# A change to a kernel

A Trainium2 kernel in raw Bass for eight cores. Each change is traced through the code before it is run; then its result is given, and at the end why.

## The inputs

From the reference program:

~~~python
D_MODEL = 2048
BATCH = 1
SEQ = 512
DEPTH = 1
D_MIX = D_MODEL
D_ATTN = D_MIX // 2
D_CONV = D_MIX - D_ATTN
ATTN_HEAD_DIM = 64
ATTN_VALUE_DIM = 2 * ATTN_HEAD_DIM
N_ATTN_HEADS = D_ATTN // ATTN_VALUE_DIM
QK_COLS = N_ATTN_HEADS * 2 * ATTN_HEAD_DIM
V_COLS = N_ATTN_HEADS * ATTN_VALUE_DIM
GLU_COLS = 2 * D_CONV
D_IN_PROJ = 2 * QK_COLS + V_COLS + GLU_COLS
CONV_WIDTH = 31
QUERY_BLOCK = 128
REL_BUCKETS = 32
REL_MAX_EXACT = REL_BUCKETS // 2
REL_MAX_DISTANCE = 128
PEER_HEADS = 8
PEER_N_KEYS = 128
PEER_N_EXPERTS = PEER_N_KEYS * PEER_N_KEYS
PEER_KEY_DIM = 256
PEER_HALF_DIM = PEER_KEY_DIM // 2
PEER_TOPK = 16
PEER_TOKEN_BLOCK = 128
LN_EPS = 1e-5
DEEPNORM_ALPHA = (2.0 * DEPTH) ** 0.25
DEEPNORM_BETA = (8.0 * DEPTH) ** -0.25
kernel_name = "hybrid_diffattn_conformer_peer_deepnorm"
_drawn_inputs = setup_inputs
def setup_inputs(seed: int = 0) -> dict:
    key = jax.random.key(seed)
    ks = jax.random.split(key, 24)
    f32 = jnp.float32
    nrm = lambda k, shape: jax.random.normal(k, shape, f32)
    L = DEPTH
    return {
        "x": nrm(ks[0], (BATCH, SEQ, D_MODEL)),
        "w_in": nrm(ks[1], (L, D_MODEL, D_IN_PROJ)) * D_MODEL ** -0.5,
        "b_glu": 0.02 * nrm(ks[2], (L, GLU_COLS)),
        "conv_w": nrm(ks[3], (L, CONV_WIDTH, D_CONV)) * CONV_WIDTH ** -0.5,
        "conv_b": 0.02 * nrm(ks[4], (L, D_CONV)),
        "conv_ln_g": 1.0 + 0.02 * nrm(ks[5], (L, D_CONV)),
        "conv_ln_b": 0.02 * nrm(ks[6], (L, D_CONV)),
        "lambda_q1": 0.1 * nrm(ks[7], (L, ATTN_HEAD_DIM)),
        "lambda_k1": 0.1 * nrm(ks[8], (L, ATTN_HEAD_DIM)),
        "lambda_q2": 0.1 * nrm(ks[9], (L, ATTN_HEAD_DIM)),
        "lambda_k2": 0.1 * nrm(ks[10], (L, ATTN_HEAD_DIM)),
        "subln_g": 1.0 + 0.02 * nrm(ks[11], (L, ATTN_VALUE_DIM)),
        "rel_bias": 0.1 * nrm(ks[12], (REL_BUCKETS, N_ATTN_HEADS)),
        "w_out": nrm(ks[13], (L, D_MIX, D_MODEL)) * (D_MIX ** -0.5) * DEEPNORM_BETA,
        "ln1_g": 1.0 + 0.02 * nrm(ks[14], (L, D_MODEL)),
        "ln1_b": 0.02 * nrm(ks[15], (L, D_MODEL)),
        "peer_wq": nrm(ks[16], (L, D_MODEL, PEER_HEADS * PEER_KEY_DIM)) * D_MODEL ** -0.5,
        "peer_keys": nrm(ks[17], (L, PEER_HEADS, 2, PEER_N_KEYS, PEER_HALF_DIM)) * PEER_HALF_DIM ** -0.5,
        "peer_u": nrm(ks[18], (L, PEER_N_EXPERTS, D_MODEL)) * D_MODEL ** -0.5,
        "peer_v": nrm(ks[19], (L, PEER_N_EXPERTS, D_MODEL)) * DEEPNORM_BETA,
        "ln2_g": 1.0 + 0.02 * nrm(ks[20], (L, D_MODEL)),
        "ln2_b": 0.02 * nrm(ks[21], (L, D_MODEL)),
    }
def setup_inputs(seed=0):
    import zlib
    import numpy as np
    out = dict(_drawn_inputs(seed))
    spreads = {}
    factors = {'b_glu': 2.91,
     'conv_ln_g': 2.832,
     'conv_ln_b': 3.117,
     'lambda_q2': 3.453,
     'lambda_k2': 5.172,
     'ln2_g': 8.247,
     'ln2_b': 7.945,
     'lambda_q1': 3.561,
     'lambda_k1': 4.627,
     'subln_g': 2.932}
    for name, (base, spread) in spreads.items():
        noise = np.random.default_rng([zlib.crc32(name.encode()), seed]).standard_normal(out[name].shape)
        drawn = base * np.exp(spread * noise) if base else spread * noise
        out[name] = __import__('jax').numpy.asarray(drawn.astype(out[name].dtype))
    for name, factor in factors.items():
        out[name] = (out[name] * factor).astype(out[name].dtype)
    return out
~~~

## The kernel

This version passes the check below. Parts that the changes do not touch are left out, as marked.

~~~python
import math
from contextlib import ExitStack
import numpy as np
import concourse.bass as bass
from concourse import mybir
from concourse.alu_op_type import AluOpType as ALU
F32 = mybir.dt.float32
F32R = mybir.dt.float32r
U32 = mybir.dt.uint32
ACT = mybir.ActivationFunctionType
AX_X = mybir.AxisListType.X
CORES = 8
P = 128
T = 512
OWN = T // CORES
D = 2048
KT = D // P
CB = 512
HEADS = 8
DH = 64
DC = 1024
CT = DC // P
TAPS = 31
HALO = TAPS - 1
CONV_T = HALO + OWN
CH_PAR = TAPS + 5
BUCKETS = 32
MAX_EXACT = BUCKETS // 2
MAX_DISTANCE = 128
PH = 8
NK = 128
TOPK = 16
EPS = 1e-5
ALPHA = 2.0 ** 0.25
LAMBDA_INIT = 0.8 - 0.6 * math.exp(-0.3 * 0)
MASKED = -1.0e30
TAKEN = -3.0e38
QK_COLS = HEADS * 2 * DH
V_COL0 = 2 * QK_COLS
GLU_COL0 = V_COL0 + HEADS * 2 * DH
BV = OWN - 1 + T
LN_DVE = 3
LK, UK = 4, 2
RAW_SLOTS = 6
HI_SLOTS = 6
KEY_SLOTS = 4
SLOT_BYTES = LK * 512 * 4
ROOMS = RAW_SLOTS + KEY_SLOTS + 4
BLOCK_UNITS = KT // UK
LOADS = ("KGGGGG" * 2 + "KGGGGGG" + "K" + "Q" * 8 + "KKKK" + "OOOO" + "XOXOXX"
         + "V" * 8 + "OO" + "A" * 8 + "W" * 16)
UNITS = len(LOADS) * LK // UK
def at(kind, n):
    return 2 * [l for l, k in enumerate(LOADS) if k == kind][n // 2] + n % 2
def unit(u):
    return LOADS[u // 2], 2 * LOADS[:u // 2].count(LOADS[u // 2]) + u % 2
U_WQ = at("W", 0)
WIDE = [u for u in range(UNITS) if unit(u)[0] in "GKX"]
def wide_before(u):
    return sum(w < u for w in WIDE)
PRODUCTS = ((0, 0), (0, 1), (1, 0))
K_BANKS = (0, 1, 2, 3)
GLU_BANKS = (4, 5, 4, 5)
GLU_T_BANKS = (6, 7)
Q_BANKS = (4, 5)
QT_BANKS = (6, 4)
CONV_BANK, LOGIT_BANK, TURN_BANK = 4, 6, 7
PX_BANKS = (0, 1)
PV_BANKS = (6, 7, 0, 1)
AT_BANK = 6
ACC = (5, 4, 3, 2)
X1_BANKS = (6, 7, 0, 1)
QP_BANKS = (0, 1)
SC_BANKS = (6, 7)
TAIL = 96
REST = T - TAIL
PARTS = ((0, 2), (2, 4), (4, 8), (8, 12), (12, 16))
PART_AT = {("K", 0): 0, ("K", 1): 1, ("G", 2): 2, ("G", 4): 3, ("G", 6): 4, ("K", 2): 2, ("K", 4): 3, ("K", 6): 4}
SLOTS = 4 * TOPK
SPREADS = 8
ROUTE_AFTER = {1: 8, 2: 14, 3: 22}
GATES_LATER = 3
FIRST_ROWS = 4
FIRST_LATE = U_WQ + 12
# ... lines 85 to 97 left out
FREE_AT = ([-1] * RAW_SLOTS + [at("K", KT - 1)] * KEY_SLOTS
           + [at("O", 0), at("O", 3), at("O", 7), at("V", KT - 1)])
def load_slots():
    free = list(FREE_AT)
    slots = []
    for l in range(UNITS // 2):
        slots.append(min(range(ROOMS), key=lambda s: free[s]))
        free[slots[-1]] = 2 * l + 1
    before = [max((k for k in range(l) if slots[k] == slots[l]), default=None) for l in range(len(slots))]
    return slots, before
# ... lines 108 to 115 left out
    def __init__(self, eng, sem):
        self.eng, self.sem, self.total = eng, sem, 0
    def __call__(self, ins):
        self.total += 1
        return ins.then_inc(self.sem, 1)
    def wait(self, behind=0):
        if self.total > behind:
            self.eng.wait_ge(self.sem, self.total - behind)
def layer(nc, x_tailT, x_restT, x_loads, x_own, par, lam_rows, weights, rel_bias_t,
          gb_first, keys_t, peer_u, peer_v, gb_second, out):
    bias_rows = nc.dram_tensor("bias_rows", [HEADS, BV], F32, kind="Internal")
    BASE, END = 16512, 229344
    top = [BASE]
    def place(name, shape, dt, at=None):
        size = (int(np.prod(shape[1:])) * 4 + 31) // 32 * 32
        if at is None:
            at = top[0]
            top[0] += size
        assert at + size <= END, (name, at + size - END)
        return nc.alloc_sbuf_tensor_at(name, shape, dt, offset=at), at, at + size
    def fixed(name, shape, dt):
        return place(name, shape, dt)[0]
    actT, ACTT = place("actT", [P, KT, 2, T], F32R)[:2]
    RAW = place("rows", [P, RAW_SLOTS, LK, CB], F32)[1]
    hi, HI, HI_END = place("hi", [P, HI_SLOTS, UK, CB], F32R)
# ... lines 141 to 147 left out
    PR_END = top[0]
    ex, EX, EX_END = place("ex", [P, 2, T], F32)
    bias_t, BIAS, BIAS_END = place("bias_t", [P, 2, T], F32)
    qblk, QBLK = place("qblk", [P, HEADS, 2 * OWN], F32)[:2]
    x_tail, X_TAIL = place("x_tail", [P, KT, TAIL], F32)[:2]
    mixT = place("mixT", [P, KT, OWN], F32, X_TAIL)[0]
    x1T = place("x1T", [P, KT, OWN], F32, HI + 2 * 2 * D * 2)[0]
    conv_in, CONV_IN, _ = place("conv_in", [P, CT, CONV_T], F32)
# ... lines 156 to 163 left out
    alpha_id = fixed("alpha_id", [OWN, P], F32)
    ones = fixed("ones", [P, P], F32)
    pair_sum = fixed("pair_sum", [P, OWN], F32)
    jmat = fixed("jmat", [P, 2, OWN], F32)
    iota_top = fixed("iota_top", [P, TOPK], F32)
    conv_mu, e_ = place("conv_mu", [P, OWN], F32, MISC + CB * 4)[0::2]
    conv_std, e_ = place("conv_std", [P, OWN], F32, e_)[0::2]
# ... lines 171 to 176 left out
    ln_stats = fixed("ln_stats", [OWN, 4, 6], F32)
    ln_mv = fixed("ln_mv", [OWN, 2], F32)
    ln_rstd = fixed("ln_rstd", [OWN, 1], F32)
    ln_shift = fixed("ln_shift", [OWN, 1], F32)
    x_rest, e_ = place("x_rest", [P, KT, REST], F32, KT_AT)[0::2]
    assert e_ <= PT_END
    rel_t, e_ = place("rel_t", [HEADS, BUCKETS], F32, EX)[0::2]
    bv, e_ = place("bv", [HEADS, BV], F32, e_)[0::2]
    lam_in, e_ = place("lam_in", [P, 4, DH], F32, e_)[0::2]
    lam_pr, e_ = place("lam_pr", [P, 2, DH], F32, e_)[0::2]
    lam_s, e_ = place("lam_s", [P, 2], F32, e_)[0::2]
    neg_lam, e_ = place("neg_lam", [P, 1], F32, e_)[0::2]
# ... lines 189 to 195 left out
    x1, e_ = place("x1", [P, D], F32, KT_AT + SLOT_BYTES)[0::2]
    assert e_ <= PT
    keysT, LATER = place("keysT", [P, 2 * PH, NK], F32, PX + SLOT_BYTES)[0::2]
    gb1 = place("gb1", [OWN, 2, D], F32, PT)[0]
# ... lines 200 to 202 left out
    qpT, e_ = place("qpT", [P, 2, 4, OWN], F32, LATER)[0::2]
    sc2, e_ = place("sc2", [P, 2, NK], F32, e_)[0::2]
    cand, e_ = place("cand", [P, 1, TOPK * TOPK], F32, e_)[0::2]
    cand2, e_ = place("cand2", [P, 1, TOPK * TOPK], F32, e_)[0::2]
    spread, e_ = place("spread", [P, SPREADS, OWN], F32, e_)[0::2]
    assert e_ <= LOW_END
    sq_junk = place("sq_junk", [P, HEADS // 2, P], F32, LOW_END)[0]
    qs2, e_ = place("qs2", [P, 2, CB], F32, LOW_END)[0::2]
    top_v, e_ = place("top_v", [P, 2, TOPK], F32, e_)[0::2]
    top_i, e_ = place("top_i", [P, 2, TOPK], U32, e_)[0::2]
    top_f, e_ = place("top_f", [P, 2, TOPK], F32, e_)[0::2]
    best_v, e_ = place("best_v", [P, 1, TOPK], F32, e_)[0::2]
    best_c, e_ = place("best_c", [P, 1, TOPK], U32, e_)[0::2]
    pick_u, e_ = place("pick_u", [P, 2, TOPK], U32, e_)[0::2]
    pick_f, e_ = place("pick_f", [P, 2, TOPK], F32, e_)[0::2]
    ij, e_ = place("ij", [P, 2, TOPK], F32, e_)[0::2]
    name_f, e_ = place("name_f", [P, TOPK], F32, e_)[0::2]
    gate, e_ = place("gate", [P, SLOTS], F32, e_)[0::2]
    gsum, e_ = place("gsum", [P, 2], F32, e_)[0::2]
    idx, e_ = place("idx", [P, SLOTS], U32, e_)[0::2]
    dots, e_ = place("dots", [P, SLOTS], F32, e_)[0::2]
    gelu, e_ = place("gelu", [P, SLOTS], F32, e_)[0::2]
    assert e_ <= PX_END
    gb2, e_ = place("gb2", [OWN, 2, D], F32, HI)[0::2]
    assert e_ <= HI_END
    slot_of, load_before = load_slots()
    ring = sorted(range(ROOMS), key=lambda s: max(l for l in range(UNITS // 2) if slot_of[l] == s))
    u_slots, v_slots = ring[0:1] + ring[2:5], ring[1:2] + ring[5:]
    def row_buffer(s):
        return raw[s][:, :, :].rearrange("p j c -> p (j c)")
    ctx = ExitStack()
    with ctx:
        psum = ctx.enter_context(nc.psum_tensor("psum", [P, 8, CB], F32))
        def sem(name):
            return ctx.enter_context(nc.semaphore(name))
# ... lines 238 to 260 left out
        at_rec, map_w, p_ps, p_hi, p_lo = sem("at_rec"), sem("map_w"), sem("p_ps"), sem("p_hi"), sem("p_lo")
# ... lines 262 to 264 left out
        own_in, gb1_in, gb2_in, keys_in = sem("own_in"), sem("gb1_in"), sem("gb2_in"), sem("keys_in")
        low_ok, res_step, ln_stat = sem("low_ok"), sem("res_step"), sem("ln_stat")
        ln_mvs, ln_std, ln_r, ln_c, ln_y, ln_z, ln_zg, ln_yp = (sem(n) for n in (
            "ln_mvs", "ln_std", "ln_r", "ln_c", "ln_y", "ln_z", "ln_zg", "ln_yp"))
# ... lines 269 to 272 left out
        v_in = [sem(f"v_in{s}") for s in range(len(v_slots))]
        dot_ok, gelu_ok, spread_ok, v_used = (sem(n) for n in ("dot_ok", "gelu_ok", "spread_ok", "v_used"))
        alpha_ok, sum_ok, y_out = sem("alpha_ok"), sem("sum_ok"), sem("y_out")
        PARAMS = 3 * 16
        def wait_low(eng, u):
            eng.wait_ge(unit_lo, wide_before(u) + 1)
        def wait_normed(eng, which, c):
            if c < LN_DVE:
                eng.wait_ge(ln_y, which * LN_DVE + c + 1)
            else:
                eng.wait_ge(ln_yp, which + 1)
        def unit_rows(u, slots):
            l, k0 = u * UK // LK, u * UK % LK
            return slots[slot_of[l]][:, k0:k0 + UK, :]
        def unit_raw(u):
            return unit_rows(u, raw)
        def unit_low(u):
            return unit_rows(u, raw_low)
        block = ctx.enter_context(nc.Block())
        @block.sync
        def _(sp):
            def source(l):
                if LOADS[l] == "X":
                    return x_loads[LOADS[:l].count("X")]
                return weights[l - LOADS[:l].count("X")]
            def load(l):
                s = slot_of[l]
                if load_before[l] is not None:
                    sp.wait_ge(unit_used, 2 * load_before[l] + 2)
                elif homes[s] == MISC:
                    sp.wait_ge(cl_mul, 1)
                elif homes[s] == EX:
                    sp.wait_ge(p_ps, HEADS)
                elif s >= RAW_SLOTS:
                    sp.wait_ge(unit_used, FREE_AT[s] + 1)
                sp.dma_start(row_buffer(s), source(l)).then_inc(raw_in[s], 16)
            def load_x(i, dst, src, arrived):
                k0, k1 = PARTS[i]
                sp.dma_start(dst[:, k0:k1, :], src[:, k0:k1, :]).then_inc(arrived[i], 16)
            def load_window(u):
                window_parts(u, lambda i: load_x(i, x_tail, x_tailT, tail_in),
                             lambda i: load_x(i, x_rest, x_restT, rest_in))
            for n in range(2):
                load_window(n)
                half = slice(n * UK * CB, (n + 1) * UK * CB)
                sp.dma_start(row_buffer(slot_of[0])[:, half], source(0)[:, half]).then_inc((first_in, raw_in[slot_of[0]])[n], 16)
            for l in range(1, UNITS // 2):
                load_window(2 * l)
                load(l)
            sp.wait_ge(unit_used, UNITS)
            sp.dma_start(gb2[:, :, :], gb_second).then_inc(gb2_in, 16)
            for c in range(4):
                wait_normed(sp, 1, c)
                sp.dma_start(out[:, c * CB:(c + 1) * CB], x1[0:OWN, c * CB:(c + 1) * CB]).then_inc(y_out, 16)
            sp.wait_ge(y_out, 4 * 16)
        @block.gpsimd
        def _(pool):
            nc.gpsimd.memset(ident[:, :], 0.0).then_inc(consts, 1)
            nc.gpsimd.memset(ones[:, :], 1.0).then_inc(consts, 1)
            nc.gpsimd.memset(pair_sum[:, :], 0.0).then_inc(consts, 1)
            nc.gpsimd.iota(iota_top[:, :], pattern=[[1, TOPK]], base=0, channel_multiplier=0,
                           allow_small_or_imprecise_dtypes=True).then_inc(consts, 1)
            nc.gpsimd.memset(qblk[:, :, :], 0.0).then_inc(q_zero, 1)
            pool.wait_ge(consts, 4)
            nc.gpsimd.affine_select(out=ident[:, :], in_=ident[:, :], compare_op=ALU.not_equal, fill=1.0,
                                    base=0, pattern=[[-1, P]], channel_multiplier=1).then_inc(consts, 1)
            for half in range(2):
                nc.gpsimd.affine_select(out=pair_sum[:, :], in_=pair_sum[:, :], compare_op=ALU.not_equal, fill=1.0,
                                        base=-half * OWN, pattern=[[-1, OWN]], channel_multiplier=1).then_inc(consts, 1)
                pool.wait_ge(consts, 6 + half)
            def mask_bias(h):
                pool.wait_ge(bias_in[h % 2], 32 * (h // 2 + 1))
                b = bias_t[:, h % 2, :]
                nc.gpsimd.tensor_tensor(b, b, pad_s, ALU.add).then_inc(bias_ok, 1)
            def gamma_beta(which, gb, gb_sem):
                pool.wait_ge(gb_sem, 16)
                pool.wait_ge(ln_z, which + 1)
                a = x1[0:OWN, LN_DVE * CB:D]
                nc.gpsimd.tensor_tensor(a, a, gb[:, 0, LN_DVE * CB:D], ALU.mult).then_inc(ln_zg, 1)
                pool.wait_ge(ln_zg, which + 1)
                nc.gpsimd.tensor_tensor(a, a, gb[:, 1, LN_DVE * CB:D], ALU.add).then_inc(ln_yp, 1)
            def gather(table, slots, arrived, j):
                s = j % len(slots)
                if j < len(slots):
                    pool.wait_ge(unit_used, 2 * max(l for l in range(UNITS // 2) if slot_of[l] == slots[s]) + 2)
                nc.gpsimd.indirect_dma_start(row_buffer(slots[s]), None, table[0],
                                             bass.IndirectOffsetOnAxis(idx[:, j:j + 1], 0)).then_inc(arrived[s], 16)
            def gather_u(j):
                if j % TOPK == 0 and j or j == 1:
                    pool.wait_ge(idx_ok, j // TOPK + 1)
                if j >= len(u_slots):
                    pool.wait_ge(dot_ok, j - len(u_slots) + 1)
                gather(peer_u, u_slots, u_in, j)
            def gather_v(j):
                if j >= len(v_slots):
                    pool.wait_ge(v_used, j - len(v_slots) + 1)
                gather(peer_v, v_slots, v_in, j)
            pool.wait_ge(par_in, PARAMS)
            for h in range(HEADS):
                mask_bias(h)
            gamma_beta(0, gb1, gb1_in)
            pool.wait_ge(idx_first, 1)
            gather_u(0)
            gather_v(0)
            for j in range(1, FIRST_ROWS):
                gather_u(j)
            u, v = FIRST_ROWS, 1
            while v < SLOTS:
                if u < SLOTS:
                    gather_u(u)
                    u += 1
                ready = u - 1 if u < SLOTS else SLOTS
                for _ in range(min(2, ready - v)):
                    gather_v(v)
                    v += 1
            gamma_beta(1, gb2, gb2_in)
        @block.scalar
        def _(act):
            def high(u):
                l = u * UK // LK
                if u == 0:
                    act.wait_ge(first_in, 16)
                else:
                    act.wait_ge(raw_in[slot_of[l]], 16 * slot_of[:l + 1].count(slot_of[l]))
                n = wide_before(u)
                if n >= HI_SLOTS:
                    act.wait_ge(unit_used, WIDE[n - HI_SLOTS] + 1)
                nc.scalar.activation(hi[:, n % HI_SLOTS, :, :], unit_raw(u), ACT.Copy).then_inc(unit_hi, 1)
# ... lines 401 to 430 left out
            def conv_mean():
                act.wait_ge(cl_sum, 1)
                nc.scalar.activation(conv_mu[:, :], psum[:, CONV_BANK, 0:OWN], ACT.Copy, scale=1.0 / DC).then_inc(cl_mu, 1)
            def conv_squares():
                act.wait_ge(cl_sub, 1)
                nc.scalar.activation(conv_sq[:, :, :], conv_y[:, :, :], ACT.Square).then_inc(cl_sq, 1)
            def conv_deviation():
                act.wait_ge(cl_sum, 2)
                nc.scalar.activation(conv_std[:, :], psum[:, CONV_BANK, 0:OWN], ACT.Sqrt, scale=1.0 / DC, bias=EPS).then_inc(cl_std, 1)
# ... lines 440 to 483 left out
            def load_residual():
                act.dma_start(x1[0:OWN, :], x_own).then_inc(own_in, 16)
            def load_first_norm():
                act.wait_ge(unit_used, at("V", 0))
                act.dma_start(gb1[:, :, :], gb_first).then_inc(gb1_in, 16)
            def load_sub_keys():
                act.wait_ge(unit_used, at("V", KT - 1) + 1)
                act.dma_start(keysT[:, :, :], keys_t).then_inc(keys_in, 16)
            def low_rows(cb):
                act.wait_ge(unit_used, at("A", 4 * cb + 3) + 1)
                nc.scalar.activation(low_half[:, cb, :], psum[OWN:P, ACC[cb], :], ACT.Copy).then_inc(low_ok, 1)
            def centre(which):
                act.wait_ge(ln_mvs, which + 1)
                nc.scalar.activation(ln_rstd[:, :], ln_mv[:, 1:2], ACT.Sqrt, bias=EPS).then_inc(ln_std, 1)
                act.wait_ge(ln_r, 2 * which + 2)
                a = x1[0:OWN, LN_DVE * CB:D]
                nc.scalar.activation(a, a if which == 0 else psum[0:OWN, ACC[LN_DVE], :], ACT.Identity, scale=ln_rstd[:, :], bias=ln_shift[:, :]).then_inc(ln_z, 1)
            def keep_x1T(c):
                act.wait_ge(x1_t, c + 1)
                nc.scalar.activation(x1T[:, 4 * c:4 * c + 4, :], psum[:, X1_BANKS[c], 0:4 * OWN].rearrange("p (k t) -> p k t", k=4),
                                     ACT.Copy).then_inc(x1T_ok, 1)
            def x1_copy():
                for c in range(4):
                    wait_normed(act, 0, c)
                nc.scalar.activation(x1[OWN:P, :], x1[0:OWN, :], ACT.Copy).then_inc(x1_twin, 1)
            def keep_queries2(g):
                act.wait_ge(unit_used, U_WQ + (g + 1) * BLOCK_UNITS)
                nc.scalar.activation(qs2[:, g % 2, :], psum[:, ACC[g], :], ACT.Copy).then_inc(qs2_ok, 1)
            def gate_exp(g):
                act.wait_ge(diff_ok, g + 1)
                a = gate[:, g * TOPK:(g + 1) * TOPK]
                nc.scalar.activation(a, a, ACT.Exp).then_inc(g_exp, 1)
# ... lines 516 to 522 left out
            def then(kind, n, task, *args):
                after[at(kind, n)].append(lambda: task(*args))
            def when_used(kind, n, task, *args):
                after[follow(kind, n)].append(lambda: task(*args))
# ... lines 527 to 567 left out
            then("O", 15, keep_attn)
            for cb in range(4):
                then("A", 4 * cb + 3, low_rows, cb)
            then("W", 5, centre, 0)
            for c in range(4):
                then("W", 5, keep_x1T, c)
            for g in range(3):
# ... lines 575 to 584 left out
            for j in range(SLOTS):
                act.wait_ge(dot_ok, j + 1)
                nc.scalar.activation(gelu[:, j:j + 1], dots[:, j:j + 1], ACT.Gelu).then_inc(gelu_ok, 1)
                for g, dots_before in ROUTE_AFTER.items():
                    if j == dots_before:
                        gate_exp(g)
            nc.scalar.activation(ms[:, 1:2], ms[:, 0:1], ACT.Sqrt)
            centre(1)
        @block.tensor
        def _(pe):
            def parts(u):
                return hi[:, wide_before(u) % HI_SLOTS, :, :], unit_low(u)
# ... lines 597 to 734 left out
            def keep_clock(n, bank):
                for _ in range(n):
                    nc.tensor.matmul(psum[:, bank, 0:P], ones[:, :], ones[:, :], start=True, stop=True)
            def x1_transposes(c):
                wait_normed(pe, 0, c)
                for k in range(4):
                    last = nc.tensor.transpose(psum[:, X1_BANKS[c], k * OWN:(k + 1) * OWN],
                                               x1[0:OWN, (4 * c + k) * P:(4 * c + k + 1) * P], ident[0:OWN, 0:OWN])
                last.then_inc(x1_t, 1)
# ... lines 744 to 759 left out
            def then(kind, n, task, *args):
                after[at(kind, n)].append(lambda: task(*args))
# ... lines 762 to 824 left out
            def add_rows(j):
                pe.wait_ge(spread_ok, j + 1)
                pe.wait_ge(v_in[j % len(v_slots)], 16 * (j // len(v_slots) + 1))
                for c in range(4):
                    last = nc.tensor.matmul(psum[0:OWN, ACC[c], :], spread[:, j % SPREADS, :],
                                            row_buffer(v_slots[j % len(v_slots)])[:, c * CB:(c + 1) * CB],
                                            start=False, stop=j == SLOTS - 1)
                    if j == SLOTS - 1:
                        last.then_inc(sum_ok, 1)
                if j < SLOTS - 1:
                    last.then_inc(v_used, 1)
            pe.wait_ge(qs2_ok, 4)
            for c in range(4):
                nc.tensor.matmul(psum[0:OWN, ACC[c], :], alpha_id[:, 0:OWN], x1[0:OWN, c * CB:(c + 1) * CB], start=True, stop=False)
            for j in range(SLOTS):
                add_rows(j)
                if j == SLOTS - 3:
                    keep_clock(10, QP_BANKS[0])
        @block.vector
        def _(dve):
            def low(u):
                dve.wait_ge(unit_hi, wide_before(u) + 1)
                nc.vector.tensor_tensor(unit_low(u), unit_raw(u), hi[:, wide_before(u) % HI_SLOTS, :, :].bitcast(F32),
                                        ALU.subtract).then_inc(unit_lo, 1)
            def tail_low(i):
                dve.wait_ge(tail_hi, i + 1)
# ... lines 851 to 896 left out
                def of_channel(n):
                    return chan[:, half, n:n + 1].broadcast_to([P, 4, OWN])
                def products(tap):
                    return conv_pr[tap % 3][:, :, :]
# ... lines 901 to 920 left out
            def over_channels(t):
                return t[:, :].unsqueeze(1).broadcast_to([P, CT, OWN])
            def sum_tiles(src):
                return nc.vector.reduce_sum(conv_s[:, 0 if src is conv_y else 1, :], src[:, :, :].rearrange("p c t -> p t c"), AX_X)
# ... lines 925 to 959 left out
            def head_norm():
# ... lines 961 to 967 left out
                dve.wait_ge(attn_n, 2)
                nc.vector.tensor_tensor(a3, a3, sub_g.unsqueeze(1).broadcast_to([P, HEADS // 2, P]), ALU.mult).then_inc(attn_ok, 1)
            residual = Steps(dve, res_step)
            def add_mix(cb):
# ... lines 972 to 974 left out
                residual(nc.vector.tensor_tensor(cols, psum[0:OWN, ACC[cb], :], low_half[:, cb, :], ALU.add))
                residual.wait()
                nc.vector.bn_stats(ln_stats[:, cb, :], cols).then_inc(ln_stat, 1)
            def layer_norm(which, gb, gb_sem):
                dve.wait_ge(ln_stat, 4 * (which + 1))
                nc.vector.bn_aggr(ln_mv[:, :], ln_stats[:, :, :].rearrange("p a s -> p (a s)")).then_inc(ln_mvs, 1)
                dve.wait_ge(ln_std, which + 1)
                nc.vector.reciprocal(ln_rstd[:, :], ln_rstd[:, :]).then_inc(ln_r, 1)
                dve.wait_ge(ln_r, 2 * which + 1)
                nc.vector.scalar_tensor_tensor(ln_shift[:, :], ln_mv[:, 0:1], -1.0, ln_rstd[:, :], ALU.mult, ALU.mult).then_inc(ln_r, 1)
                dve.wait_ge(gb_sem, 16)
            def scale_columns(which, gb, c, src):
                a = x1[0:OWN, c * CB:(c + 1) * CB]
                nc.vector.scalar_tensor_tensor(a, src, ln_mv[:, 0:1], gb[:, 0, c * CB:(c + 1) * CB],
                                               ALU.subtract, ALU.mult).then_inc(ln_c, 1)
                dve.wait_ge(ln_c, which * LN_DVE + c + 1)
                nc.vector.scalar_tensor_tensor(a, a, ln_rstd[:, :], gb[:, 1, c * CB:(c + 1) * CB],
                                               ALU.mult, ALU.add).then_inc(ln_y, 1)
            def first_norm():
                layer_norm(0, gb1, gb1_in)
                scale_columns(0, gb1, 0, x1[0:OWN, 0 * CB:1 * CB])
                scale_columns(0, gb1, 1, x1[0:OWN, 1 * CB:2 * CB])
                scale_columns(0, gb1, 2, x1[0:OWN, 2 * CB:3 * CB])
            route = Steps(dve, rt)
            def top16(values, spare, best, where, n, with_best=None):
                for r in range(n):
                    route(nc.vector.max(best[:, r, 0:8], values[:, r, :]))
                route.wait()
                for r in range(n):
                    route(nc.vector.match_replace(spare[:, r, :], best[:, r, 0:8], values[:, r, :], TAKEN))
                for r in range(n):
                    route(nc.vector.max_index(where[:, r, 0:8], best[:, r, 0:8], values[:, r, :]))
                if with_best:
                    route.wait()
                    with_best()
                else:
                    route.wait(n)
                for r in range(n):
                    route(nc.vector.max(best[:, r, 8:16], spare[:, r, :]))
                route.wait()
                for r in range(n):
                    route(nc.vector.max_index(where[:, r, 8:16], best[:, r, 8:16], spare[:, r, :]))
            def join_queries2(g):
                dve.wait_ge(qp_ps, g + 1)
                both = psum[:, QP_BANKS[g % 2], :].rearrange("p (r n t) -> p r t n", r=4, n=2)
                nc.vector.reduce_sum(qpT[:, g % 2, :, :], both, AX_X).then_inc(qp_ok, 1)
# ... lines 1021 to 1026 left out
            def route_head(g):
                dve.wait_ge(sc_ps, 1 if g == 0 else PH // 2)
                route.wait()
                found = psum[:, SC_BANKS[g % 2], g // 2 * 2 * NK:(g // 2 + 1) * 2 * NK].rearrange("p (r n) -> p r n", r=2)
                top16(found, sc2, top_v, top_i, 2, first_expert if g == 0 else None)
                route.wait()
                first = bass.AP(top_v, 0, [[2 * TOPK, P], [1, TOPK], [0, TOPK]])
                second = bass.AP(top_v, TOPK, [[2 * TOPK, P], [0, TOPK], [1, TOPK]])
                route(nc.vector.tensor_tensor(cand[:, 0, :].rearrange("p (a b) -> p a b", a=TOPK), first, second, ALU.add))
                route(nc.vector.tensor_copy(top_f[:, :, :], top_i[:, :, :]))
                route.wait()
                top16(cand, cand2, best_v, best_c, 1)
                route.wait()
                route(nc.vector.tensor_scalar(pick_u[:, 0, :], best_c[:, 0, :], 4, None, ALU.logical_shift_right))
                route(nc.vector.tensor_scalar(pick_u[:, 1, :], best_c[:, 0, :], 15, None, ALU.bitwise_and))
                route.wait()
                route(nc.vector.tensor_copy(pick_f[:, :, :], pick_u[:, :, :]))
                route.wait()
                one = [t[:, 0, :].rearrange("p (k a) -> p k a", k=TOPK) for t in (cand, cand2)]
                for half in range(2):
                    rank = bass.AP(pick_f, half * TOPK, [[2 * TOPK, P], [1, TOPK], [0, TOPK]])
                    places = bass.AP(iota_top, 0, [[TOPK, P], [0, TOPK], [1, TOPK]])
                    route(nc.vector.tensor_tensor(one[half], rank, places, ALU.is_equal))
                for half in range(2):
                    names = bass.AP(top_f, half * TOPK, [[2 * TOPK, P], [0, TOPK], [1, TOPK]])
                    route.wait(1)
                    route(nc.vector.tensor_tensor(one[half], one[half], names, ALU.mult))
                for half in range(2):
                    route.wait(1)
                    route(nc.vector.reduce_sum(ij[:, half, :], one[half], AX_X))
                route.wait()
                route(nc.vector.scalar_tensor_tensor(name_f[:, :], ij[:, 0, :], float(NK), ij[:, 1, :], ALU.mult, ALU.add))
                route.wait()
                s = slice(g * TOPK, (g + 1) * TOPK)
                known = 1 if g == 0 else 0
                nc.vector.tensor_copy(idx[:, g * TOPK + known:(g + 1) * TOPK], name_f[:, known:]).then_inc(idx_ok, 1)
                nc.vector.tensor_tensor(gate[:, s], best_v[:, 0, :], bass.AP(best_v, 0, [[TOPK, P], [0, TOPK]]),
                                        ALU.subtract).then_inc(diff_ok, 1)
            def gates(g):
                e = gate[:, g * TOPK:(g + 1) * TOPK]
                dve.wait_ge(g_exp, g + 1)
                route(nc.vector.reduce_sum(gsum[:, 0:1], e, AX_X))
                route.wait()
                route(nc.vector.reciprocal(gsum[:, 1:2], gsum[:, 0:1]))
                route.wait()
                nc.vector.tensor_scalar(e, e, gsum[:, 1:2], None, ALU.mult).then_inc(gate_ok, 1)
# ... lines 1073 to 1087 left out
            def then(kind, n, task, *args):
                after[at(kind, n)].append(lambda: task(*args))
            def when_used(kind, n, task, *args):
                after[follow(kind, n)].append(lambda: task(*args))
# ... lines 1092 to 1149 left out
            for u in range(FIRST_LATE, UNITS):
                if u == FIRST_LATE:
                    gates(0)
                    dve.wait_ge(x1_twin, 1)
                if u in (U_WQ + 21, U_WQ + 29):
                    join_queries2((u - U_WQ) // 8 - 1)
                if u % 4 == 3:
# ... lines 1157 to 1168 left out
                        route_head(g)
                    if j == dots_before + GATES_LATER:
                        gates(g)
            for c in range(4):
                dve.wait_ge(sum_ok, c + 1)
                nc.vector.bn_stats(ln_stats[:, c, :], psum[0:OWN, ACC[c], :]).then_inc(ln_stat, 1)
            layer_norm(1, gb2, gb2_in)
            for c in range(LN_DVE):
                scale_columns(1, gb2, c, psum[0:OWN, ACC[c], :])
def in_slot_order(rows):
    return rows.reshape(-1, P, rows.shape[1]).transpose(1, 0, 2).reshape(P, LK * CB)
def weight_loads(w_in, w_out, wq):
    loads = []
    for l, kind in enumerate(LOADS):
        n = 2 * LOADS[:l].count(kind)
        b, r = divmod(n, BLOCK_UNITS)
        w, col = w_in, 0
        if kind == "X":
            continue
        if kind == "G":
            b, col = (2, 0, 3, 1)[b], GLU_COL0
        elif kind == "K" and n < BLOCK_UNITS:
            col = QK_COLS
        elif kind == "K":
            row, col = n % 4 * LK * P, QK_COLS + CB + (n - BLOCK_UNITS) // 4 * CB // 2
            loads.append(in_slot_order(w[row:row + 2 * LK * P, col:col + CB // 2]))
            continue
        elif kind == "V":
            col = V_COL0
        elif kind in "OA":
            w, b, r = w_out, n // 4, n % 4 + (CT // UK if kind == "O" else 0)
        elif kind == "W":
            w = wq
        row, col = r * UK * P, col + b * CB
        loads.append(in_slot_order(w[row:row + LK * P, col:col + CB]))
    return np.stack(loads)
def kernel(x, w_in, b_glu, conv_w, conv_b, conv_ln_g, conv_ln_b, lambda_q1, lambda_k1, lambda_q2, lambda_k2, subln_g,
# ... lines 1206 to 1208 left out
    x = np.asarray(x)[0]
    def twice(g, b):
        return np.broadcast_to(np.stack([np.asarray(g)[0], np.asarray(b)[0]]), (OWN, 2, D))
    channels = np.concatenate([np.asarray(conv_w)[0], np.asarray(conv_b), np.asarray(conv_ln_g), np.asarray(conv_ln_b),
                               np.asarray(b_glu)[0].reshape(2, DC)]).reshape(CH_PAR, CT, P).transpose(2, 1, 0).reshape(P, CT * CH_PAR)
    by_pairs = np.asarray(peer_wq).reshape(D, 2, PH // 2, CB // 2).transpose(0, 2, 1, 3).reshape(D, D)
    shared = {
        "weights": weight_loads(np.asarray(w_in)[0], np.asarray(w_out)[0], by_pairs), "peer_u": peer_u, "peer_v": peer_v,
        "lam_rows": np.broadcast_to(np.concatenate([np.asarray(a) for a in (lambda_q1, lambda_k1, lambda_q2, lambda_k2)]), (P, 4, DH)),
        "gb_first": twice(ln1_g, ln1_b), "gb_second": twice(ln2_g, ln2_b),
        "rel_bias_t": np.asarray(rel_bias).T,
        "keys_t": np.asarray(peer_keys)[0].reshape(2 * PH, NK, P).transpose(2, 0, 1),
    }
# ... lines 1222 to 1238 left out
    args = {n: nc.dram_tensor(n, a.shape, F32, kind="ExternalInput").ap() for n, a in in_maps[0].items()}
    out = nc.dram_tensor("out", (OWN, D), F32, kind="ExternalOutput").ap()
# ... lines 1241 to 1244 left out
~~~

## The check

Each version is built for the chip and then run in the instruction-level simulator with its race detector on. The run must end, and the outputs must be finite and agree with the reference within bounds. A version can fail by a data race, a semaphore race, a deadlock, NaN or inf, wrong values, a read of memory that it has not written, or a refusal by the build. The simulator fills memory that was never written with NaN and refuses most reads of bytes that still belong to an earlier tile. The race detector takes semaphore waits and drains, with what follows from them, as order. Queue order serves between TensorE's matmuls and transposes, except in the row-tile case below; on another engine it does not order a compute instruction's write after an earlier compute instruction's read, whatever the distance. It also counts as data races, when nothing orders them, two engines on one PSUM bank and 32-partition quadrant, reads included; two matmuls from different row tiles of one tiling mode into one bank and quadrant; and two Pool instructions in which different Q7 cores both read or both write the same 16 partitions, the cores being counted from each operand's start partition. A wait on an engine's compute instruction covers its earlier compute instructions. Most reads of SBUF or PSUM bytes last written under another tensor's name are refused, padding included.

## Change 1, to the kernel above

~~~diff
--- before.py
+++ after.py
@@ -40,6 +40,8 @@
 GLU_COL0 = V_COL0 + HEADS * 2 * DH
 BV = OWN - 1 + T
 LN_DVE = 3
+HALF = D // 2
+LAST_CUTS = (0, CB, CB + CB // 2, HALF)
 LK, UK = 4, 2
 RAW_SLOTS = 6
 HI_SLOTS = 6
@@ -149,7 +151,8 @@
     ex, EX, EX_END = place("ex", [P, 2, T], F32)
     bias_t, BIAS, BIAS_END = place("bias_t", [P, 2, T], F32)
     qblk, QBLK = place("qblk", [P, HEADS, 2 * OWN], F32)[:2]
-    x_tail, X_TAIL = place("x_tail", [P, KT, TAIL], F32)[:2]
+    x_tail, X_TAIL, MOMENTS_END = place("x_tail", [P, KT, TAIL], F32)
+    MOMENTS = X_TAIL + KT * OWN * 4
     mixT = place("mixT", [P, KT, OWN], F32, X_TAIL)[0]
     x1T = place("x1T", [P, KT, OWN], F32, HI + 2 * 2 * D * 2)[0]
     conv_in, CONV_IN, _ = place("conv_in", [P, CT, CONV_T], F32)
@@ -208,6 +211,12 @@
     assert e_ <= LOW_END
     sq_junk = place("sq_junk", [P, HEADS // 2, P], F32, LOW_END)[0]
     qs2, e_ = place("qs2", [P, 2, CB], F32, LOW_END)[0::2]
+    y_stats, y_end = place("y_stats", [P, 2, 6], F32, MOMENTS)[0::2]
+    y_mv, y_end = place("y_mv", [P, 2], F32, y_end)[0::2]
+    y_own = [place(f"y_own{n}", [P, 1], F32, y_end + n * 32)[0] for n in range(4)]
+    assert y_end + 4 * 32 <= MOMENTS_END
+    half_sum = jmat[:, 0, :]
+    y = x1[:, 0:HALF]
     top_v, e_ = place("top_v", [P, 2, TOPK], F32, e_)[0::2]
     top_i, e_ = place("top_i", [P, 2, TOPK], U32, e_)[0::2]
     top_f, e_ = place("top_f", [P, 2, TOPK], F32, e_)[0::2]
@@ -223,7 +232,7 @@
     dots, e_ = place("dots", [P, SLOTS], F32, e_)[0::2]
     gelu, e_ = place("gelu", [P, SLOTS], F32, e_)[0::2]
     assert e_ <= PX_END
-    gb2, e_ = place("gb2", [OWN, 2, D], F32, HI)[0::2]
+    gb2, e_ = place("gb2", [P, 2, HALF], F32, HI)[0::2]
     assert e_ <= HI_END
     slot_of, load_before = load_slots()
     ring = sorted(range(ROOMS), key=lambda s: max(l for l in range(UNITS // 2) if slot_of[l] == s))
@@ -273,14 +282,25 @@
         v_in = [sem(f"v_in{s}") for s in range(len(v_slots))]
         dot_ok, gelu_ok, spread_ok, v_used = (sem(n) for n in ("dot_ok", "gelu_ok", "spread_ok", "v_used"))
         alpha_ok, sum_ok, y_out = sem("alpha_ok"), sem("sum_ok"), sem("y_out")
+        y_stat, y_moments, y_halves, y_var, y_std, y_step = (sem(n) for n in ("y_stat", "y_moments", "y_halves", "y_var", "y_std", "y_step"))
+        y_shift, y_cols, y_z, y_zg, y_pool = (sem(n) for n in ("y_shift", "y_cols", "y_z", "y_zg", "y_pool"))
+        half_ok = sem("half_ok")
         PARAMS = 3 * 16
         def wait_low(eng, u):
             eng.wait_ge(unit_lo, wide_before(u) + 1)
-        def wait_normed(eng, which, c):
+        def wait_normed(eng, c):
             if c < LN_DVE:
-                eng.wait_ge(ln_y, which * LN_DVE + c + 1)
+                eng.wait_ge(ln_y, c + 1)
             else:
-                eng.wait_ge(ln_yp, which + 1)
+                eng.wait_ge(ln_yp, 1)
+        def store_half(eng, h):
+            for n in range(3):
+                if n < 2:
+                    eng.wait_ge(y_cols, n + 1)
+                else:
+                    eng.wait_ge(y_pool, 1)
+                a, b = LAST_CUTS[n], LAST_CUTS[n + 1]
+                eng.dma_start(out[:, h * HALF + a:h * HALF + b], y[h * OWN:(h + 1) * OWN, a:b]).then_inc(y_out, 16)
         def unit_rows(u, slots):
             l, k0 = u * UK // LK, u * UK % LK
             return slots[slot_of[l]][:, k0:k0 + UK, :]
@@ -321,10 +341,8 @@
                 load(l)
             sp.wait_ge(unit_used, UNITS)
             sp.dma_start(gb2[:, :, :], gb_second).then_inc(gb2_in, 16)
-            for c in range(4):
-                wait_normed(sp, 1, c)
-                sp.dma_start(out[:, c * CB:(c + 1) * CB], x1[0:OWN, c * CB:(c + 1) * CB]).then_inc(y_out, 16)
-            sp.wait_ge(y_out, 4 * 16)
+            store_half(sp, 0)
+            sp.wait_ge(y_out, 6 * 16)
         @block.gpsimd
         def _(pool):
             nc.gpsimd.memset(ident[:, :], 0.0).then_inc(consts, 1)
@@ -344,13 +362,20 @@
                 pool.wait_ge(bias_in[h % 2], 32 * (h // 2 + 1))
                 b = bias_t[:, h % 2, :]
                 nc.gpsimd.tensor_tensor(b, b, pad_s, ALU.add).then_inc(bias_ok, 1)
-            def gamma_beta(which, gb, gb_sem):
-                pool.wait_ge(gb_sem, 16)
-                pool.wait_ge(ln_z, which + 1)
+            def gamma_beta():
+                pool.wait_ge(gb1_in, 16)
+                pool.wait_ge(ln_z, 1)
                 a = x1[0:OWN, LN_DVE * CB:D]
-                nc.gpsimd.tensor_tensor(a, a, gb[:, 0, LN_DVE * CB:D], ALU.mult).then_inc(ln_zg, 1)
-                pool.wait_ge(ln_zg, which + 1)
-                nc.gpsimd.tensor_tensor(a, a, gb[:, 1, LN_DVE * CB:D], ALU.add).then_inc(ln_yp, 1)
+                nc.gpsimd.tensor_tensor(a, a, gb1[:, 0, LN_DVE * CB:D], ALU.mult).then_inc(ln_zg, 1)
+                pool.wait_ge(ln_zg, 1)
+                nc.gpsimd.tensor_tensor(a, a, gb1[:, 1, LN_DVE * CB:D], ALU.add).then_inc(ln_yp, 1)
+            def last_columns():
+                pool.wait_ge(gb2_in, 16)
+                pool.wait_ge(y_z, 1)
+                cols = slice(LAST_CUTS[2], HALF)
+                nc.gpsimd.tensor_tensor(y[:, cols], y[:, cols], gb2[:, 0, cols], ALU.mult).then_inc(y_zg, 1)
+                pool.wait_ge(y_zg, 1)
+                nc.gpsimd.tensor_tensor(y[:, cols], y[:, cols], gb2[:, 1, cols], ALU.add).then_inc(y_pool, 1)
             def gather(table, slots, arrived, j):
                 s = j % len(slots)
                 if j < len(slots):
@@ -370,7 +395,7 @@
             pool.wait_ge(par_in, PARAMS)
             for h in range(HEADS):
                 mask_bias(h)
-            gamma_beta(0, gb1, gb1_in)
+            gamma_beta()
             pool.wait_ge(idx_first, 1)
             gather_u(0)
             gather_v(0)
@@ -385,7 +410,7 @@
                 for _ in range(min(2, ready - v)):
                     gather_v(v)
                     v += 1
-            gamma_beta(1, gb2, gb2_in)
+            last_columns()
         @block.scalar
         def _(act):
             def high(u):
@@ -492,19 +517,27 @@
             def low_rows(cb):
                 act.wait_ge(unit_used, at("A", 4 * cb + 3) + 1)
                 nc.scalar.activation(low_half[:, cb, :], psum[OWN:P, ACC[cb], :], ACT.Copy).then_inc(low_ok, 1)
-            def centre(which):
-                act.wait_ge(ln_mvs, which + 1)
+            def centre():
+                act.wait_ge(ln_mvs, 1)
                 nc.scalar.activation(ln_rstd[:, :], ln_mv[:, 1:2], ACT.Sqrt, bias=EPS).then_inc(ln_std, 1)
-                act.wait_ge(ln_r, 2 * which + 2)
+                act.wait_ge(ln_r, 2)
                 a = x1[0:OWN, LN_DVE * CB:D]
-                nc.scalar.activation(a, a if which == 0 else psum[0:OWN, ACC[LN_DVE], :], ACT.Identity, scale=ln_rstd[:, :], bias=ln_shift[:, :]).then_inc(ln_z, 1)
+                nc.scalar.activation(a, a, ACT.Identity, scale=ln_rstd[:, :], bias=ln_shift[:, :]).then_inc(ln_z, 1)
+            def last_norm():
+                act.wait_ge(y_var, 1)
+                nc.scalar.activation(y_own[2][:, :], y_own[1][:, :], ACT.Sqrt, bias=EPS).then_inc(y_std, 1)
+                act.wait_ge(y_shift, 1)
+                act.wait_ge(gelu_ok, SLOTS)
+                cols = slice(LAST_CUTS[2], HALF)
+                nc.scalar.activation(y[:, cols], psum[:, ACC[1], LAST_CUTS[2] - CB:HALF - CB], ACT.Identity,
+                                     scale=y_own[2][:, :], bias=y_own[3][:, :]).then_inc(y_z, 1)
             def keep_x1T(c):
                 act.wait_ge(x1_t, c + 1)
                 nc.scalar.activation(x1T[:, 4 * c:4 * c + 4, :], psum[:, X1_BANKS[c], 0:4 * OWN].rearrange("p (k t) -> p k t", k=4),
                                      ACT.Copy).then_inc(x1T_ok, 1)
             def x1_copy():
                 for c in range(4):
-                    wait_normed(act, 0, c)
+                    wait_normed(act, c)
                 nc.scalar.activation(x1[OWN:P, :], x1[0:OWN, :], ACT.Copy).then_inc(x1_twin, 1)
             def keep_queries2(g):
                 act.wait_ge(unit_used, U_WQ + (g + 1) * BLOCK_UNITS)
@@ -568,7 +601,7 @@
             then("O", 15, keep_attn)
             for cb in range(4):
                 then("A", 4 * cb + 3, low_rows, cb)
-            then("W", 5, centre, 0)
+            then("W", 5, centre)
             for c in range(4):
                 then("W", 5, keep_x1T, c)
             for g in range(3):
@@ -589,7 +622,8 @@
                     if j == dots_before:
                         gate_exp(g)
             nc.scalar.activation(ms[:, 1:2], ms[:, 0:1], ACT.Sqrt)
-            centre(1)
+            last_norm()
+            store_half(act, 1)
         @block.tensor
         def _(pe):
             def parts(u):
@@ -736,7 +770,7 @@
                 for _ in range(n):
                     nc.tensor.matmul(psum[:, bank, 0:P], ones[:, :], ones[:, :], start=True, stop=True)
             def x1_transposes(c):
-                wait_normed(pe, 0, c)
+                wait_normed(pe, c)
                 for k in range(4):
                     last = nc.tensor.transpose(psum[:, X1_BANKS[c], k * OWN:(k + 1) * OWN],
                                                x1[0:OWN, (4 * c + k) * P:(4 * c + k + 1) * P], ident[0:OWN, 0:OWN])
@@ -825,21 +859,31 @@
             def add_rows(j):
                 pe.wait_ge(spread_ok, j + 1)
                 pe.wait_ge(v_in[j % len(v_slots)], 16 * (j // len(v_slots) + 1))
-                for c in range(4):
-                    last = nc.tensor.matmul(psum[0:OWN, ACC[c], :], spread[:, j % SPREADS, :],
-                                            row_buffer(v_slots[j % len(v_slots)])[:, c * CB:(c + 1) * CB],
-                                            start=False, stop=j == SLOTS - 1)
+                for b in range(2):
+                    for h in range(2):
+                        last = nc.tensor.matmul(psum[h * OWN:(h + 1) * OWN, ACC[b], :], spread[:, j % SPREADS, :],
+                                                row_buffer(v_slots[j % len(v_slots)])[:, (2 * h + b) * CB:(2 * h + b + 1) * CB],
+                                                start=False, stop=j == SLOTS - 1)
                     if j == SLOTS - 1:
                         last.then_inc(sum_ok, 1)
                 if j < SLOTS - 1:
                     last.then_inc(v_used, 1)
+            def join_halves():
+                pe.wait_ge(half_ok, 1)
+                pe.wait_ge(y_moments, 1)
+                for h in range(2):
+                    last = nc.tensor.matmul(psum[h * OWN:(h + 1) * OWN, SC_BANKS[0], 0:2], half_sum, y_mv[:, :], start=True, stop=True)
+                last.then_inc(y_halves, 1)
             pe.wait_ge(qs2_ok, 4)
-            for c in range(4):
-                nc.tensor.matmul(psum[0:OWN, ACC[c], :], alpha_id[:, 0:OWN], x1[0:OWN, c * CB:(c + 1) * CB], start=True, stop=False)
+            for b in range(2):
+                for h in range(2):
+                    nc.tensor.matmul(psum[h * OWN:(h + 1) * OWN, ACC[b], :], alpha_id[:, 0:OWN],
+                                     x1[0:OWN, (2 * h + b) * CB:(2 * h + b + 1) * CB], start=True, stop=False)
             for j in range(SLOTS):
                 add_rows(j)
                 if j == SLOTS - 3:
                     keep_clock(10, QP_BANKS[0])
+            join_halves()
         @block.vector
         def _(dve):
             def low(u):
@@ -975,26 +1019,22 @@
                 residual(nc.vector.tensor_tensor(cols, psum[0:OWN, ACC[cb], :], low_half[:, cb, :], ALU.add))
                 residual.wait()
                 nc.vector.bn_stats(ln_stats[:, cb, :], cols).then_inc(ln_stat, 1)
-            def layer_norm(which, gb, gb_sem):
-                dve.wait_ge(ln_stat, 4 * (which + 1))
+            def scale_columns(c):
+                cols = slice(c * CB, (c + 1) * CB)
+                a = x1[0:OWN, cols]
+                nc.vector.scalar_tensor_tensor(a, a, ln_mv[:, 0:1], gb1[:, 0, cols], ALU.subtract, ALU.mult).then_inc(ln_c, 1)
+                dve.wait_ge(ln_c, c + 1)
+                nc.vector.scalar_tensor_tensor(a, a, ln_rstd[:, :], gb1[:, 1, cols], ALU.mult, ALU.add).then_inc(ln_y, 1)
+            def first_norm():
+                dve.wait_ge(ln_stat, 4)
                 nc.vector.bn_aggr(ln_mv[:, :], ln_stats[:, :, :].rearrange("p a s -> p (a s)")).then_inc(ln_mvs, 1)
-                dve.wait_ge(ln_std, which + 1)
+                dve.wait_ge(ln_std, 1)
                 nc.vector.reciprocal(ln_rstd[:, :], ln_rstd[:, :]).then_inc(ln_r, 1)
-                dve.wait_ge(ln_r, 2 * which + 1)
+                dve.wait_ge(ln_r, 1)
                 nc.vector.scalar_tensor_tensor(ln_shift[:, :], ln_mv[:, 0:1], -1.0, ln_rstd[:, :], ALU.mult, ALU.mult).then_inc(ln_r, 1)
-                dve.wait_ge(gb_sem, 16)
-            def scale_columns(which, gb, c, src):
-                a = x1[0:OWN, c * CB:(c + 1) * CB]
-                nc.vector.scalar_tensor_tensor(a, src, ln_mv[:, 0:1], gb[:, 0, c * CB:(c + 1) * CB],
-                                               ALU.subtract, ALU.mult).then_inc(ln_c, 1)
-                dve.wait_ge(ln_c, which * LN_DVE + c + 1)
-                nc.vector.scalar_tensor_tensor(a, a, ln_rstd[:, :], gb[:, 1, c * CB:(c + 1) * CB],
-                                               ALU.mult, ALU.add).then_inc(ln_y, 1)
-            def first_norm():
-                layer_norm(0, gb1, gb1_in)
-                scale_columns(0, gb1, 0, x1[0:OWN, 0 * CB:1 * CB])
-                scale_columns(0, gb1, 1, x1[0:OWN, 1 * CB:2 * CB])
-                scale_columns(0, gb1, 2, x1[0:OWN, 2 * CB:3 * CB])
+                dve.wait_ge(gb1_in, 16)
+                for c in range(LN_DVE):
+                    scale_columns(c)
             route = Steps(dve, rt)
             def top16(values, spare, best, where, n, with_best=None):
                 for r in range(n):
@@ -1150,6 +1190,8 @@
             for u in range(FIRST_LATE, UNITS):
                 if u == FIRST_LATE:
                     gates(0)
+                    dve.wait_ge(p_ps, HEADS)
+                    nc.vector.tensor_scalar(half_sum, pair_sum[:, :], 0.5, None, ALU.mult).then_inc(half_ok, 1)
                     dve.wait_ge(x1_twin, 1)
                 if u in (U_WQ + 21, U_WQ + 29):
                     join_queries2((u - U_WQ) // 8 - 1)
@@ -1169,12 +1211,30 @@
                         route_head(g)
                     if j == dots_before + GATES_LATER:
                         gates(g)
-            for c in range(4):
-                dve.wait_ge(sum_ok, c + 1)
-                nc.vector.bn_stats(ln_stats[:, c, :], psum[0:OWN, ACC[c], :]).then_inc(ln_stat, 1)
-            layer_norm(1, gb2, gb2_in)
-            for c in range(LN_DVE):
-                scale_columns(1, gb2, c, psum[0:OWN, ACC[c], :])
+            last = Steps(dve, y_step)
+            for b in range(2):
+                dve.wait_ge(sum_ok, b + 1)
+                nc.vector.bn_stats(y_stats[:, b, :], psum[:, ACC[b], :]).then_inc(y_stat, 1)
+            dve.wait_ge(y_stat, 2)
+            nc.vector.bn_aggr(y_mv[:, :], y_stats[:, :, :].rearrange("p a s -> p (a s)")).then_inc(y_moments, 1)
+            dve.wait_ge(y_moments, 1)
+            dve.wait_ge(y_halves, 1)
+            mean, var = psum[:, SC_BANKS[0], 0:1], psum[:, SC_BANKS[0], 1:2]
+            last(nc.vector.tensor_tensor(y_own[0][:, :], y_mv[:, 0:1], mean, ALU.subtract))
+            last.wait()
+            nc.vector.scalar_tensor_tensor(y_own[1][:, :], y_own[0][:, :], y_own[0][:, :], var, ALU.mult, ALU.add).then_inc(y_var, 1)
+            last(nc.vector.tensor_copy(y_mv[:, 0:1], mean))
+            dve.wait_ge(y_std, 1)
+            last(nc.vector.reciprocal(y_own[2][:, :], y_own[2][:, :]))
+            last.wait()
+            nc.vector.scalar_tensor_tensor(y_own[3][:, :], y_mv[:, 0:1], -1.0, y_own[2][:, :], ALU.mult, ALU.mult).then_inc(y_shift, 1)
+            dve.wait_ge(gb2_in, 16)
+            for n in range(2):
+                cols = slice(LAST_CUTS[n], LAST_CUTS[n + 1])
+                last(nc.vector.scalar_tensor_tensor(y[:, cols], psum[:, ACC[n], 0:LAST_CUTS[n + 1] - LAST_CUTS[n]], y_mv[:, 0:1], gb2[:, 0, cols],
+                                                    ALU.subtract, ALU.mult))
+                last.wait()
+                nc.vector.scalar_tensor_tensor(y[:, cols], y[:, cols], y_own[2][:, :], gb2[:, 1, cols], ALU.mult, ALU.add).then_inc(y_cols, 1)
 def in_slot_order(rows):
     return rows.reshape(-1, P, rows.shape[1]).transpose(1, 0, 2).reshape(P, LK * CB)
 def weight_loads(w_in, w_out, wq):
@@ -1209,13 +1269,16 @@
     x = np.asarray(x)[0]
     def twice(g, b):
         return np.broadcast_to(np.stack([np.asarray(g)[0], np.asarray(b)[0]]), (OWN, 2, D))
+    def twice_by_halves(g, b):
+        both = np.stack([np.asarray(g)[0], np.asarray(b)[0]]).reshape(2, 2, HALF)
+        return np.repeat(both.transpose(1, 0, 2), OWN, axis=0)
     channels = np.concatenate([np.asarray(conv_w)[0], np.asarray(conv_b), np.asarray(conv_ln_g), np.asarray(conv_ln_b),
                                np.asarray(b_glu)[0].reshape(2, DC)]).reshape(CH_PAR, CT, P).transpose(2, 1, 0).reshape(P, CT * CH_PAR)
     by_pairs = np.asarray(peer_wq).reshape(D, 2, PH // 2, CB // 2).transpose(0, 2, 1, 3).reshape(D, D)
     shared = {
         "weights": weight_loads(np.asarray(w_in)[0], np.asarray(w_out)[0], by_pairs), "peer_u": peer_u, "peer_v": peer_v,
         "lam_rows": np.broadcast_to(np.concatenate([np.asarray(a) for a in (lambda_q1, lambda_k1, lambda_q2, lambda_k2)]), (P, 4, DH)),
-        "gb_first": twice(ln1_g, ln1_b), "gb_second": twice(ln2_g, ln2_b),
+        "gb_first": twice(ln1_g, ln1_b), "gb_second": twice_by_halves(ln2_g, ln2_b),
         "rel_bias_t": np.asarray(rel_bias).T,
         "keys_t": np.asarray(peer_keys)[0].reshape(2 * PH, NK, P).transpose(2, 0, 1),
     }
~~~

### Trace

1. The hunks in order.
- Constants: HALF = 1024, LAST_CUTS = (0, 512, 768, 1024).
- `x_tail` now also returns its end; MOMENTS = X_TAIL + 16·64·4 = X_TAIL + 4096.
- New views: `y_stats`, `y_mv` and four `y_own` at MOMENTS; `half_sum` = jmat[:, 0, :]; `y` = x1[:, 0:1024] on 128 partitions.
- `gb2` becomes [128, 2, 1024] at HI.
- Twelve semaphores (y_stat to y_pool, half_ok); `wait_normed` loses `which`; `store_half` is new.
- SP stores half 0 and waits y_out 96.
- Pool: `gamma_beta` serves the first norm only; `last_columns` handles y[:, 768:1024].
- ACT: `centre` serves the first norm only; `last_norm` reads bank ACC[1]; `store_half(act, 1)`.
- PE: `add_rows` and the seed matmuls put the two column halves on partitions 0-63 and 64-127 of banks 5 and 4; `join_halves` writes bank 6.
- DVE: first norm rewritten, `half_sum` computed, last norm rewritten for 128 partitions.
- Host: `twice_by_halves`.

2. Space and names. `x_tail` is 16·96·4 = 6144 bytes, `mixT` covers the first 4096, so 2048 remain. `y_stats` 48→64, `y_mv` 32, `y_own` 4·32 = 128: 224 bytes. `y_end` is used, so `e_` still continues from `qs2`. `y_stats` is first written by `bn_stats`, `y_mv` by `bn_aggr`, `y_own[0]`, `[1]`, `[3]` by DVE and `[2]` by ACT's Sqrt, each under its own name before its read. `gb2` takes 8192 bytes per partition against 16384 before; `x1T` begins at HI + 16384, outside it. The `gb2` DMA still follows `sp.wait_ge(unit_used, UNITS)`.

3. `gb_second` shape: stack gives (2, 2048), reshape (2, 2, 1024), transpose to (half, g/b, 1024), repeat 64 gives (128, 2, 1024). Partition 64 gets half 1's gamma and beta. It agrees with `gb2` and with the output columns `h * HALF + a`.

4. Seed and accumulation. For b=0, h=0: psum[0:64, 5] from x1 columns 0:512; b=0, h=1: psum[64:128, 5] from columns 1024:1536; b=1: bank 4 from 512:1024 and 1536:2048. Could the second `start=True` wipe the first half's bits? The Trainium skill's PSUM page limits the clear to the bank and the written quadrants; quadrants 0-1 and 2-3 are disjoint. `add_rows` uses the same mapping: j=0 and j=31 end with `v_used`, j=63 increments `sum_ok` after h=1 of each b, hence 1 and 2. DVE waits b+1 and reads bank 5 while PE may still write bank 4: different banks. ACT's earlier reads of ACC (all 128 partitions) are closed by `pe.wait_ge(qs2_ok, 4)`.

5. Row tiles: the seed has K = 64 from partition 0, the row matmuls K = 128 from partition 0. Both seeds use the same row position and only the column position moves, so no two row tiles of one mode meet in a bank and quadrant.

6. `join_halves`. `pair_sum[p, t]` is 1 at p = t and p = t + 64; half of it averages the two partition halves. Both outputs get (average mean, average var). Then d = own mean − mean, var = d·d + average var, which is the exact variance of two equal halves. Each DVE instruction here has one PSUM tensor input. Could PE overwrite bank 6 while DVE still reads scores? PE waits `y_moments`, a late DVE instruction that covers the earlier route reads. `keep_clock` writes bank 0. DVE reads bank 6 after `y_halves`.

7. `half_sum` over `jmat`: DVE waits `p_ps` 8 before writing. The uses of `jmat` are in left-out lines, so their end cannot be fully traced; the wait covers PE's work up to the last p_ps. PE reads it after `half_ok`. `pair_sum` is written by Pool long before.

8. Small chain on DVE, with y_step values: subtract (1), wait 1; y_var; copy of mean into `y_mv` (2). Does the copy overwrite `y_mv` under a reader? The subtract that read it was waited for, and PE's read is behind `y_halves`. Wait y_std 1; reciprocal in place (3); wait 3 covers the copy; y_shift. ACT's `y_shift` wait covers the reciprocal. Closed.

9. Writes over x1. `y` overwrites columns the dots read. DVE reaches those writes only after `sum_ok` 2 and `y_halves`; PE's j=63 needed `spread_ok` 64. The dot and spread bodies are left out, but ACT's `gelu` waits `dot_ok` 64 and `last_norm` waits `gelu_ok` 64 and `y_shift`, so ACT's write follows the dots. PE's reads of x1 precede `y_halves`.

10. Who reads which bank in the last norm? DVE: for n=0, `psum[:, ACC[0], 0:512]`, bank 5; for n=1, `psum[:, ACC[n], 0:LAST_CUTS[n + 1] - LAST_CUTS[n]]` = `psum[:, 4, 0:256]`. ACT: `psum[:, ACC[1], LAST_CUTS[2] - CB:HALF - CB]` = `psum[:, 4, 256:512]`. Same bank 4, all four quadrants, two engines, disjoint columns. Is there an order?
- ACT before its read: `y_var`, `y_std` is its own, `y_shift` 1, `gelu_ok` 64. `y_shift` is incremented before either DVE pass of the loop, so it cannot put ACT after the n=1 read.
- DVE before its n=1 read: `gb2_in` 16 and its own y_step waits (4 after n=0). Nothing waits `y_z`, `y_zg` or `y_pool`; only Pool waits `y_z`, and only SP and ACT's stores wait `y_pool`.
So ACT's Identity read and DVE's n=1 read are unordered in both directions. The PSUM page states that a ScalarE read with a VectorE read of one bank and quadrant collides even at disjoint columns, and the check counts this as a data race, reads included. After the statistics, the old code gave ACT bank ACC[3] alone while DVE read ACC[0] to ACC[2]; folding into two banks made them share.

11. Earlier reads of bank 4 in the tail: `bn_stats` for b=1 precedes `y_moments`, hence y_var and ACT. That pair is ordered; only the n=1 pair remains.

12. Stores: y_cols 1, 2 then y_pool 1, each from one engine. SP's three and ACT's three DMAs make y_out 96, awaited only at the full total. No wait can be met by a partial set. Pool's multiply and add are separated by `y_zg`, over equal start partitions for all operands. No cycle: DVE waits y_halves, PE waits y_moments issued before it; ACT waits y_var, DVE waits y_std after issuing y_var.

13. Forecast: arithmetic, space and waits elsewhere close on the printed lines. The fault is step 10, present on every schedule as a missing order: ACT and DVE both read PSUM bank 4 in the last norm. A data race report is forecast.

Verdict before the run: it fails with a data race (chance of passing: 4 in 100).

### Result

The version failed with a data race.

~~~text
PsumBankConflict: PSUM bank conflict (core 0): DVE READ(psum) and the earlier Activation READ(psum) both use PSUM bank 4, partitions 0-31, and nothing orders them: the earlier instruction is Activation instruction #247 and engine DVE is only synchronized with Activation instructions through #246.
Prior Instruction I-1405 : ACT Activation wait:S[gelu_ok]>=64 out=[dt.float32@x1_125_set+768:[[2048, 128], [1, 256]]] in=[dt.float32@psum_set+2304:[[4096, 128], [1, 256]], dt.float32@y_own3_143_set:[[1, 128], [1, 1]], dt.float32@y_own2_142_set:[[1, 128], [1, 1]], 0] func=ActivationFunctionType.Identity  update:S[y_z]++1
Current Instruction I-4628 : DVE TensorScalarPtr out=[dt.float32@x1_125_set+512:[[2048, 128], [1, 256]]] in=[dt.float32@psum_set+2048:[[4096, 128], [1, 256]], dt.float32@y_mv_139_set:[[2, 128], [1, 1]], dt.float32@gb2_158_set+512:[[2048, 128], [1, 256]]] op0=AluOpType.subtract reverse0=False op1=AluOpType.mult reverse1=False apply_transpose=False is_tensor_scalar_addr=False is_scalar_tensor_tensor=True is_tensor_tensor_scan=False negate_second_output=False  update:S[y_step]++1
~~~

## Trying a fix

Step 10 found it: I-1405 is ACT's Identity read of bank 4, columns 256:512 (`+2304`), and I-4628 is DVE's n=1 read of columns 0:256 (`+2048`). DVE is synchronized through #246 only, the read is #247. DVE must wait for `y_z` before n=1.

~~~diff
--- before.py
+++ after.py
@@ -1231,4 +1231,6 @@
             dve.wait_ge(gb2_in, 16)
             for n in range(2):
+                if n == 1:
+                    dve.wait_ge(y_z, 1)
                 cols = slice(LAST_CUTS[n], LAST_CUTS[n + 1])
                 last(nc.vector.scalar_tensor_tensor(y[:, cols], psum[:, ACC[n], 0:LAST_CUTS[n + 1] - LAST_CUTS[n]], y_mv[:, 0:1], gb2[:, 0, cols],
~~~

The wait puts DVE's n=1 read of bank 4 after ACT's completed read; the n=0 pass uses bank 5 and stays free. No cycle arises: ACT needs `y_shift` and `gelu_ok` 64, both issued before this wait, and `y_z` has one increment. No space changes. What remains is a hidden fault in the last writes or stores, which touch disjoint columns or wait on their counts, so a pass is likely. Chance of passing: 92 in 100.

The patched version passed the check.

The run confirms, for the simulator only, since the patched version was not run on a chip, that the wait cures the fault. "DVE must wait for `y_z`" is too strong: ACT waiting for `y_cols` 2 before its Identity would order the pair too. In "both issued before this wait", `gelu_ok` is ACT's own count, ahead of its Identity. The overlap of DVE's n=1 pass with that Identity is given up.

## Why change 1 failed

Two engines may not access one PSUM bank and 32-partition quadrant without an order, even to read disjoint columns. The rule is in the check's text and on the Trainium skill's PSUM page, which measured such reads raising `PSUM_COLLISION` and mostly returning wrong data. Before the change, DVE's only read of bank `ACC[LN_DVE]` in the last norm was its `bn_stats`, which ACT's wait on `ln_mvs` put before the Identity; the DVE passes after it read other banks. On a chip the two reads would collide whenever they overlap in time; this kernel was not run on one.

The trace in hindsight. The forecast was right, and step 10 decided it: it names both instructions and the missing wait on `y_z`. Its words "Nothing waits" are true of DVE; Pool waits for `y_zg` as well as `y_z`.

The counts of steps 2, 8 and 12 hold when recounted: 224 bytes in the 2048 spare; y_step 1 to 4 through n = 0; y_out 96.

Step 7 rested on left-out lines for `jmat`'s other uses, and step 9 on the left-out dot and spread bodies. The patched version leaves both places as they were, so its pass settles those two doubts for the simulator.

To carry over. When a change folds accumulators into fewer PSUM banks, list for each bank and 32-partition quadrant which engines read or write it afterwards, and require an order, from waits or from what follows from them, between any two accesses by different engines, even for reads of disjoint columns.
